# A change to a kernel

A Trainium2 kernel in raw Bass. Each change is traced through the code before it is run; then its result is given, and at the end why.

## The inputs

From the reference program:

~~~python
D_MODEL = 1024
BATCH = 1
SEQ = 256
DEPTH = 2
CTX_LEN = 256
GRID_W = 64
EPS = 1e-6
N_MOD = 9
D_FF = 2816
FNET_GROUPS = 4
FNET_GROUP_DIM = 128
FNET_DIM = FNET_GROUPS * FNET_GROUP_DIM
NA_HEADS = 8
NA_HEAD_DIM = 64
NA_DIM = NA_HEADS * NA_HEAD_DIM
NA_KH = 8
NA_KW = 16
AB_IN_DIM = FNET_DIM + 3 * NA_DIM
AB_OUT_DIM = FNET_DIM + NA_DIM
MLA_HEADS = 8
MLA_NOPE = 128
MLA_ROPE = 64
MLA_V = 128
MLA_Q_RANK = 384
MLA_KV_RANK = 128
MLA_IN_DIM = MLA_Q_RANK + MLA_KV_RANK + MLA_ROPE
ROPE_BASE = 10000.0
Q_BLOCK = 128
N_EVEN = (DEPTH + 1) // 2
N_ODD = DEPTH // 2
DEPTH_2 = 1
ATTN_GROUPS = ((128, 1), (512, 4), (2048, 16))
N_ATTN_GROUPS = 3
HEADS_PER_GROUP = 8
HEAD_DIM_A = 64
ATTN_GROUP_WIDTH = HEADS_PER_GROUP * HEAD_DIM_A
ATTN_QKV_WIDTH = N_ATTN_GROUPS * ATTN_GROUP_WIDTH
DN_HEADS = 8
DN_HEAD_DIM = 128
DN_WIDTH = DN_HEADS * DN_HEAD_DIM
CONV_WIDTH = 4
CHUNK = 64
N_EXPERT_GROUPS = 4
EXPERTS_PER_GROUP = 4
N_EXPERTS = N_EXPERT_GROUPS * EXPERTS_PER_GROUP
def setup_inputs(seed=0):
    out = dict(first_inputs(seed))
    for name, value in second_inputs(seed + 1).items():
        if name != "x":
            out[name + "_2"] = value
    return out
def setup_inputs(seed=0):
    import zlib
    import numpy as np
    out = dict(_drawn_inputs(seed))
    spreads = {}
    factors = {'norm_g': 3.672,
     'ab_rpb': 8.0,
     'mla_g_q': 8.0,
     'mla_g_kv': 8.0,
     'q_norm_2': 5.176,
     'k_norm_2': 8.0,
     'dn_out_norm_2': 2.88,
     'b_router_group_2': 5.364,
     'b_router_expert_2': 8.0,
     'norm_ple_2': 18.278}
    for name, (base, spread) in spreads.items():
        noise = np.random.default_rng([zlib.crc32(name.encode()), seed]).standard_normal(out[name].shape)
        drawn = base * np.exp(spread * noise) if base else spread * noise
        out[name] = __import__('jax').numpy.asarray(drawn.astype(out[name].dtype))
    for name, factor in factors.items():
        out[name] = (out[name] * factor).astype(out[name].dtype)
    return out
~~~

## The kernel

This version passes the check below. Parts that the changes do not touch are left out, as marked.

~~~python
from contextlib import ExitStack, contextmanager
import numpy as np
import concourse.bass as bass
from concourse import mybir
F32 = mybir.dt.float32
F32R = mybir.dt.float32r
ALU = mybir.AluOpType
ACT = mybir.ActivationFunctionType
AX = mybir.AxisListType
P = 128
D = 1024
KT = D // P
SEQ = 256
TOK = 2 * SEQ
QT = SEQ // P
# ... lines 16 to 20 left out
NEG = -1e30
# ... lines 22 to 46 left out
FIRST, COUNT, READS = {}, {}, {}
# ... lines 48 to 84 left out
def host_constants():
    i = np.arange(P)
    eye = np.eye(P)
    half = (i[:, None] // 64 == i[None, :] // 64).astype(float)
# ... lines 89 to 109 left out
    add = [np.where(o, 0.0, NEG) for o in ok]
# ... lines 111 to 113 left out
    up = np.where(i[None, :] >= i[:, None], 0.0, NEG)
# ... lines 115 to 129 left out
def chunk_maker(inputs):
# ... lines 131 to 139 left out
    def up(g, u):
# ... lines 141 to 181 left out
def host_inputs(inputs):
    f = {k: np.asarray(v) for k, v in inputs.items()}
    cols = lambda v: v.reshape(-1, P).T
# ... lines 185 to 199 left out
    bias = np.where(inside, f["ab_rpb"][0][:, ri, ci], np.float32(NEG))
    bias = bias.reshape(8, QT, P, SEQ).transpose(2, 0, 1, 3)
    tall = lambda w: w.reshape(KT, P, -1).transpose(1, 0, 2).reshape(P, -1)
    w_small = np.concatenate([tall(f["w_in_2"][0][:, 8704:8720]), tall(np.concatenate(
# ... lines 204 to 206 left out
    out.update(params=np.concatenate([params[n] for n, _ in PARAMS], 1), x_t=x, bias=bias,
               ple=feat(f["p_2"][0, 0]), w_small=w_small)
    return {k: np.ascontiguousarray(v) for k, v in out.items()}
PHASES = ["ada", "ffn0", "mixer_a", "ffn1", "ffn2", "mla", "ffn3", "final", "attn_b", "delta", "merge", "moe", "ple"]
def build_program(nc, dram, out, last_phase="ple"):
    ctx = ExitStack()
    phases = PHASES[:PHASES.index(last_phase) + 1]
    with ctx:
        def sb(name, shape, dt=F32):
            return ctx.enter_context(nc.sbuf_tensor(name, shape, dt))
        def sem(name):
            return ctx.enter_context(nc.semaphore(name))
        x = sb("x", [P, KT, TOK])
        raw = [sb(f"raw{s}", [P, UNIT]) for s in range(SLOTS)]
        whi = [sb(f"whi{s}", [P, UNIT], F32R) for s in range(SLOTS)]
        wlo = [sb(f"wlo{s}", [P, UNIT], F32R) for s in range(SLOTS)]
        H = KT * TOK
        A = FF_TILES * TOK
        h_at = nc.sbuf_base
        h_all = sb("h_all", [P, 2 * H], F32R)
        a_at = nc.sbuf_base
        a_all = sb("a_all", [P, 2 * A], F32R)
        assert h_at % 32 == 0 and a_at == h_at + 8 * H and nc.sbuf_base == a_at + 8 * A
        base = sb("base", [P, 3 * P])
        par = sb("par", [P, NPAR])
        gbuf = [sb(f"gbuf{j}", [P, TOK]) for j in range(2)]
        std = [sb(f"std{j}", [P, TOK]) for j in range(2)]
        sqb = gbuf
        small_hi, small_lo = sb("small_hi", [P, 288], F32R), sb("small_lo", [P, 288], F32R)
# ... lines 236 to 242 stand in the diff
        hwork = nc.alloc_sbuf_tensor_at("hwork", [P, 2 * H], F32, offset=h_at)
        def W(at, *shape):
            n = int(np.prod(shape))
            return view(work[:, at:at + n], shape)
        def R(at, *shape):
            n = int(np.prod(shape))
            return view(a_all[:, at:at + n], shape)
        def view(ap, shape):
            if len(shape) == 1:
                return ap
            if len(shape) == 2:
                return ap.rearrange("p (a b) -> p a b", a=shape[0])
            return ap.rearrange("p (a b c) -> p a b c", a=shape[0], b=shape[1])
        h_hi, h_lo = (view(h_all[:, j * H:(j + 1) * H], (KT, TOK)) for j in range(2))
# ... lines 257 to 263 left out
        lin = ctx.enter_context(nc.psum_tensor("lin", [P, 4, 512], F32))
# ... lines 265 to 268 left out
        units_done = sem("units_done")
        lin_read = [sem(f"lin_read{b}") for b in range(4)]
# ... lines 271 to 273 left out
        def S(name):
            if name not in made:
                made[name] = sem(name)
            return made[name]
        A_U, A_Q, A_K, A_V = (j * 2048 for j in range(4))
        A_DFT, A_BIAS, A_FV, A_P, A_PT, A_CAT = 8192, 9472, 13568, 14592, 15616, 16640
        M_CQ, M_CKV, M_KR, M_QR = 0, 768, 1280, 1792
        M_CQH, M_CQL, M_CKH, M_CKL = 2816, 3584, 4352, 4864
        M_KRR, M_QRR, M_QN, M_KN, M_V, M_P, M_PT, M_ROPE, M_O = (
            5376, 5888, 6912, 8960, 13056, 17152, 18176, 19200, 19840)
        B_QK, B_V, B_BANDS, B_P, B_PT, B_OA = 0, 6144, 9216, 10368, 11904, 13440
        OA_HI, OA_LO = 20480, 21504
        D_CV, D_Z, D_A, D_T, D_TT, D_Q1, D_AT, D_TMP = 0, 6144, 8192, 10240, 12288, 14336, 16384, 18432
        C_GATE, C_M, C_MH, C_ML, OB_HI, OB_LO = 10240, 14336, 16384, 18432, 0, 2048
        h_wide = view(hwork[:, 0:H], (KT, TOK))
        def delta_table(n):
            return h_wide[:, n // 2, SEQ + (n % 2) * P:SEQ + (n % 2 + 1) * P]
        def softmax_items(kind):
            items = []
            for h in range(8):
                half, t2 = slice(64 * (h % 2), 64 * (h % 2) + 64), h // 2
                for qt in range(QT):
                    q0 = qt * P
                    if kind == "window":
                        q, k, v = W(A_Q, 4, TOK), W(A_K, 4, TOK), W(A_V, 4, 512)
                        bias = W(A_BIAS, 8, QT * SEQ)[:, h, qt * SEQ:(qt + 1) * SEQ]
# ... lines 300 to 346 left out
        NORMS = {
            "ffn0": (0, TOK, "load"), "mixer_a": (1, TOK, "down0"), "ffn1": (2, TOK, "ab_out"),
            "ffn2": (3, TOK, "down1"), "mla": (4, TOK, "down2"), "ffn3": (5, SEQ, "mla_o"),
            "final": (6, SEQ, "down3"), "attn_b": (7, SEQ, "final"), "moe": (8, SEQ, "b_out"),
            "ple": (9, SEQ, "exp_down"),
        }
        def squares_of(phase):
            return W(4096, KT, TOK) if NORMS[phase][2] in ("ab_out", "mla_o", "b_out") else h_wide
        def norm_gain(phase, k, s):
            if phase in ("ffn0", "mixer_a", "ffn1", "ffn2", "mla", "ffn3"):
# ... lines 357 to 362 stand in the diff
            return 12 if stage.startswith("down") else 16 if stage == "exp_down" else 4
        def width(stage, j):
            return 6 * P if stage.startswith("down") and j % 3 == 2 else SIZES[stage]
        beta, alpha, minus_abs, soft, decay_rate, gate = (
            view(small[:, 32:48], (2, 8)), view(small[:, 48:64], (2, 8)), view(small[:, 64:80], (2, 8)),
            view(small[:, 80:96], (2, 8)), small[:, 96:104], view(small[:, 112:128], (2, 8)))
        cum, minus_cum, tail, grown, minus_grown = (
            view(small[:, 128:144], (2, 8)), view(small[:, 144:160], (2, 8)), small[:, 160:168],
            small[:, 168:176], small[:, 176:184])
        v_rows = view(hwork[:, H:2 * H], (KT, TOK))[:, :, SEQ:TOK]
# ... lines 373 to 379 left out
        def scalar_delta(act, group_norm):
            with act.Fori(0, 6) as i:
                for j in range(4):
                    act.wait_ge(lin_read[j], i + READS["b_conv"][j] + 1)
                    act.activation(wide(W(D_CV, 24, SEQ)[:, bass.ds(i * 4 + j, 1)]), gbuf[j % 2][:, 0:SEQ], ACT.Silu)\
                        .then_inc(S("conv_done"), 1)
            with act.Fori(0, 2) as i:
                for j in range(4):
                    act.wait_ge(units_done, i * 4 + FIRST["b_z"] + j + 1)
                    act.activation(wide(W(D_Z, 8, SEQ)[:, bass.ds(i * 4 + j, 1)]), lin[:, j, 0:SEQ], ACT.Silu)\
                        .then_inc(lin_read[j], 1)
# ... lines 391 to 410 left out
            for m in range(4 * LEVELS):
# ... lines 412 to 414 left out
                act.activation(W(D_Q1, 2, 512)[:, m % 2], lin[:, m % 2], ACT.Copy).then_inc(S("q1_read"), 1)
            act.wait_ge(S("delta_o_read"), 4)
            group_norm("delta_out")
        def vector_delta(dve, own, link, parts, begin, through, split, group_norm):
            def conv_turn(i, j):
# ... lines 420 to 425 left out
                dve.wait_ge(units_done, i * 4 + FIRST["b_conv"] + j + 1)
# ... lines 427 to 433 left out
                ins.then_inc(lin_read[j], 1)
# ... lines 435 to 450 left out
            dve.tensor_tensor(tail, pair[0][:, 1, 16:24], cum[:, 0], ALU.subtract).then_inc(S("cum_ready"), 1)
            dve.wait_ge(S("grown_ready"), 1)
            link(dve.scalar_tensor_tensor(minus_grown, grown, -1.0, beta[:, 1], ALU.mult, ALU.mult))
            for r in range(6):
                dve.wait_ge(S("turn_full"), r + 1)
                for c in range(4):
                    h, n = (2 * r + c // 2, c % 2) if r < 4 else (4 * (r - 4) + c, 0)
                    dst = v_rows[:, h, n * P:(n + 1) * P] if r < 4 else k_tail[:, h]
# ... lines 459 to 461 left out
            dve.wait_ge(S("delta_tables_in"), 16)
# ... lines 463 to 536 left out
        def vector_moe(dve, own, link):
# ... lines 538 to 540 left out
            dve.wait_ge(S("desc_in"), 16)
# ... lines 542 to 553 left out
            dve.tensor_tensor(r_exp, gl, b4(gmax), ALU.subtract).then_inc(S("router_step"), 1)
# ... lines 555 to 565 left out
            dve.tensor_tensor(e2, m2, m1, ALU.subtract).then_inc(S("router_step"), 1)
# ... lines 567 to 580 left out
        def load_unit(sp, stage, i, j):
# ... lines 582 to 587 left out
            elif FIRST[stage] < SPLIT0 or (isinstance(i, int) and u < SPLIT0 + SLOTS):
                sp.wait_ge(units_done, u - SLOTS + 1)
# ... lines 590 to 611 left out
        INNER = {"up0": 0, "up1": FF_TILES, "up2": 2 * FF_TILES, "up3": 3 * FF_TILES, "exp_up": 4 * FF_TILES}
        PHASE_STAGES = {
            "ada": ["ada"], "ffn0": ["up0", "down0"], "mixer_a": ["ab_uqk", "ab_v", "ab_out"],
            "ffn1": ["up1", "down1"], "ffn2": ["up2", "down2"],
            "mla": ["mla_in", "mla_uq", "mla_uk", "mla_uv", "mla_o"], "ffn3": ["up3", "down3"], "final": [],
            "attn_b": ["b_qk", "b_v"], "delta": ["b_conv", "b_z", ], "merge": ["b_gates", "branch_a", "branch_b", "b_out"],
            "moe": ["exp_up", "exp_down"], "ple": ["ple_gate", "ple_w"],
        }
        @block.sync
        def _(sp):
            for name, dst in (("params", par[:, :]), ("c_base", base[:, :])):
                sp.dma_start(dst, dram[name]).then_inc(S("params_in"), 16)
            sp.dma_start(x[:, :, :], dram["x_t"]).then_inc(S("x_in"), 16)
            for ph in phases:
                for stage in PHASE_STAGES[ph]:
# ... lines 627 to 650 stand in the diff
            item = [0]
            group = [0]
            squares = [0]
            def done_here(ins):
                act.wait_ge(act_own, own.inc(ins))
            def norm(ph):
                n, cols, src = NORMS[ph]
                for k in range(KT):
                    if src == "load":
# ... lines 660 to 683 stand in the diff
                    act.wait_ge(units_done, i * 4 + FIRST[stage] + j + 1)
                    act.activation(place(i * 4 + j), lin[:, b, 0:cols], func, scale=scale).then_inc(lin_read[b], 1)
                n = COUNT[stage] // 4
                if n > 1:
# ... lines 688 to 693 left out
            def ffn(stage, cols):
                with act.Fori(0, COUNT[stage] // 4) as i:
                    for j in range(2):
                        g = 2 * j
                        act.wait_ge(units_done, i * 4 + FIRST[stage] + g + 1)
                        act.wait_ge(inner_ready, i * 2 + INNER[stage] + j + 1)
                        act.activation(gbuf[j][:, 0:cols], lin[:, g, 0:cols], ACT.Silu).then_inc(lin_read[g], 1)
            def group_norm(kind):
                items = group_norms(kind)
                buf = {}
                def square(n):
                    for src in items[n][0]:
# ... lines 706 to 708 left out
                        act.activation(sqb[q % 2][:, 0:src.shape[1]], src, ACT.Square).then_inc(S("group_sq"), 1)
                        squares[0] += 1
                def root(n):
                    sources, _, inv, _ = items[n]
                    cols = sources[0].shape[1]
                    g = group[0]
                    act.wait_ge(S("group_summed"), buf[n])
# ... lines 716 to 722 stand in the diff
                for n in range(len(items) + 1):
                    if n < len(items):
                        square(n)
                        buf[n] = squares[0]
                    if n:
                        root(n - 1)
            def softmaxes(kind, p_at, pt_at, p_len):
                items = softmax_items(kind)
                N = len(items)
                for t in range(N + 1):
                    if t < N:
# ... lines 734 to 738 left out
                        act.activation(W(p_at, 2, p_len)[:, t % 2, 0:cols], pair[t % 2].rearrange("p a b -> p (a b)")[:, 0:cols],
                                       ACT.Exp, bias=small[:, 16 + n % 2:17 + n % 2], scale=scale,
                                       accum_out=small[:, 18 + n % 2:19 + n % 2]).then_inc(S("exp_ready"), 1)
                    if t:
# ... lines 743 to 746 left out
                        act.activation(W(pt_at, 2, p_len)[:, (t - 1) % 2, 0:cols],
                                       lin.rearrange("p a b -> p (a b)")[:, 0:cols], ACT.Copy)\
# ... lines 749 to 751 left out
            act.activation(cond[:, :, :], view(P_("cond"), (KT, 2)), ACT.Silu).then_inc(S("cond_ready"), 1)
            row = W(0, 2, 512)
            with act.Fori(0, 18) as i:
                for j in range(2):
                    act.wait_ge(units_done, i * 8 + 4 * j + 4)
                    act.wait_ge(S("ada_turned"), i * 2 + j + 1)
                    act.activation(row[0:2, j, :], lin[0:2, j, :], ACT.Copy).then_inc(lin_read[j], 1)
            for ph in phases:
# ... lines 760 to 763 left out
                if ph == "mixer_a":
                    copy_out("ab_uqk", TOK, lambda j: W(A_U, 12, TOK)[:, bass.ds(j, 1)].rearrange("p a t -> p (a t)"))
                    for b in range(4):
                        act.wait_ge(units_done, FIRST["ab_v"] + 4)
                        act.activation(W(A_V, 4, 512)[:, b], lin[:, b], ACT.Copy).then_inc(lin_read[b], 1)
# ... lines 769 to 775 left out
                if ph == "mla":
                    for j in range(5):
                        act.wait_ge(units_done, FIRST["mla_in"] + j + 1)
                        cols = SEQ if j < 3 else TOK
                        dst = W(M_CQ, 3, SEQ)[:, j] if j < 3 else W(M_CKV if j == 3 else M_KR, TOK)
                        act.activation(dst, lin[:, j % 4, 0:cols], ACT.Copy).then_inc(lin_read[j % 4], 1)
                    act.wait_ge(lin_read[0], READS["mla_in end"][0])
                    act.wait_ge(lin_read[3], READS["mla_in end"][3])
                    group_norm("mla")
                    for n in range(12):
                        act.wait_ge(units_done, FIRST["mla_uq"] + n // 2 + 1)
                        dst = W(M_QN, 8, SEQ)[:, n] if n < 8 else W(M_QR, 4, SEQ)[:, n - 8]
                        act.activation(dst, lin[:, n % 4, 0:SEQ], ACT.Copy).then_inc(lin_read[n % 4], 1)
                    for n in range(8):
                        act.wait_ge(units_done, FIRST["mla_uk"] + n // 4 + 1)
                        act.activation(W(M_KN, 8, TOK)[:, n], lin[:, n % 4], ACT.Copy).then_inc(lin_read[n % 4], 1)
                    for n in range(8):
                        act.wait_ge(units_done, FIRST["mla_uv"] + n // 4 + 1)
                        act.activation(W(M_V, 4, 1024)[:, n % 4, (n // 4) * 512:(n // 4 + 1) * 512], lin[:, n % 4],
                                       ACT.Copy).then_inc(lin_read[n % 4], 1)
                    softmaxes("mla", M_P, M_PT, 512)
                if ph == "attn_b":
                    copy_out("b_qk", SEQ, lambda j: W(B_QK, 24, SEQ)[:, bass.ds(j, 1)].rearrange("p a t -> p (a t)"))
                    for nb in range(3):
                        for tt in range(2):
                            b = 2 * (nb % 2) + tt
                            act.wait_ge(units_done, FIRST["b_v"] + 4 * nb + 4)
                            act.activation(W(B_V, QT, 1536)[:, tt, nb * 512:(nb + 1) * 512], lin[:, b], ACT.Copy)\
                                .then_inc(lin_read[b], 1)
# ... lines 805 to 819 left out
            act.dma_start(out, x[:, :, 0:out.shape[2]]).then_inc(S("out_done"), 16)
            act.wait_ge(S("out_done"), 16)
        @block.vector
        def _(dve):
            own = Tally(vec)
            item, group = [0], [0]
            def link(ins):
                dve.wait_ge(vec, own.inc(ins))
            def split(stage, i, j):
# ... lines 829 to 833 left out
                dve.wait_ge(units_done, u - SLOTS + 1)
# ... lines 835 to 862 left out
            def parts(hi, lo, src, sem_):
                link(dve.tensor_copy(hi, src))
                dve.tensor_tensor(lo, src, hi.bitcast(F32), ALU.subtract).then_inc(sem_, 1)
            def norm(ph):
# ... lines 867 to 892 stand in the diff
                experts = stage == "exp_up"
                dve.wait_ge(units_done, i * 4 + FIRST[stage] + j + 1)
                dve.wait_ge(lin_read[j - 1], i + READS[stage][j - 1] + 1)
                g = gbuf[p][:, 0:cols]
# ... lines 897 to 900 left out
                dve.tensor_tensor(g, g, lin[:, j, 0:cols], ALU.mult).then_inc(lin_read[j], 1)
                dve.wait_ge(lin_read[j], i + READS[stage][j] + 1)
                hi, lo = (e_hi, e_lo) if experts else (a_hi, a_lo)
                at = lambda v: (v[:, t, 0:cols] if isinstance(t, int)
                                else v[:, bass.ds(t, 1), 0:cols].rearrange("p a t -> p (a t)"))
                link(dve.tensor_copy(at(hi), g))
                dve.tensor_tensor(at(lo), g, at(hi).bitcast(F32), ALU.subtract).then_inc(inner_ready, 1)
            def ffn_up(stage, cols):
# ... lines 909 to 913 left out
                through(stage, expert_turn if stage == "exp_up" else ffn_turn)
            def add_to_x(stage, j_unit, d, b, nth, scale_of, cols):
                dve.wait_ge(units_done, j_unit + 1)
# ... lines 917 to 923 left out
                ins.then_inc(lin_read[b], 1)
# ... lines 925 to 955 left out
            def softmaxes(kind, p_at, p_len):
                items = softmax_items(kind)
                N = len(items)
                for t in range(N + 2):
                    if t < N:
# ... lines 961 to 965 left out
                        m = small[:, 16 + n % 2:17 + n % 2]
                        link(dve.tensor_reduce(m, pair[t % 2].rearrange("p a b -> p (a b)")[:, 0:cols], AX.X, ALU.max))
                        dve.tensor_scalar(m, m, -scale, None, ALU.mult).then_inc(S("max_ready"), 1)
                    if 1 <= t <= N:
                        n, cols = item[0] + t - 1, items[t - 1][1]
                        dve.wait_ge(S("exp_ready"), n + 1)
                        r = small[:, 20 + n % 2:21 + n % 2]
                        link(dve.reciprocal(r, small[:, 18 + n % 2:19 + n % 2]))
                        p = W(p_at, 2, p_len)[:, (t - 1) % 2, 0:cols]
                        dve.tensor_scalar(p, p, r, None, ALU.mult).then_inc(S("probs_ready"), 1)
                    if t >= 2:
                        n, (_, _, _, _, dst, rows) = item[0] + t - 2, items[t - 2]
                        dve.wait_ge(S("o_full"), n + 1)
# ... lines 979 to 984 stand in the diff
            dve.sem_inc(inner_ready, 2)
            dve.sem_inc(S("mods_copied"), 2)
            flat = mods.rearrange("p a b -> p (a b)")
            with dve.Fori(0, 18) as i:
# ... lines 989 to 993 left out
            link(dve.tensor_tensor(mods[:, :, :], mods[:, :, :], P_("ada_b").unsqueeze(2).broadcast_to([P, 144, 2]), ALU.add))
            for layer in range(2):
                for n, m in enumerate((1, 4, 7)):
                    r = layer * 72 + m * 8
                    g = P_("norm_g")[:, (layer * 3 + n) * 8:(layer * 3 + n) * 8 + 8].unsqueeze(2).broadcast_to([P, 8, 2])
                    link(dve.scalar_tensor_tensor(gains[:, layer * 3 + n], mods[:, r:r + 8, :], 1.0, g, ALU.add, ALU.mult))
                for m in (2, 8):
                    r = layer * 72 + m * 8
                    link(dve.tensor_scalar(mods[:, r:r + 8, :], mods[:, r:r + 8, :], 0.5, None, ALU.mult))
            for ph in phases:
                if ph.startswith("ffn"):
                    n = ph[3]
                    layer, m, cols = int(n) // 2, (2, 8)[int(n) % 2], TOK if ph != "ffn3" else SEQ
                    begin("up" + n)
                    norm(ph)
                    ffn_up("up" + n, cols)
                    begin("down" + n)
                    down("down" + n, cols, layer, m)
                if ph == "mixer_a":
# ... lines 1013 to 1018 left out
                    for b in range(4):
                        dve.wait_ge(lin_read[b], READS["ab_v end"][b])
# ... lines 1021 to 1032 left out
                if ph == "mla":
# ... lines 1034 to 1045 left out
                    dve.wait_ge(S("rope_in"), 16)
                    rope = W(M_ROPE, 640)
                    cos, sin = rope[:, P:P + SEQ], rope[:, P + SEQ:P + 2 * SEQ]
                    for b in range(4):
                        dve.wait_ge(lin_read[b], READS["mla_uq end"][b])
                    link(dve.tensor_copy(W(M_KRR, TOK)[:, SEQ:TOK], W(M_KR, TOK)[:, SEQ:TOK]))
                    for n in range(5):
                        src = W(M_QR, 4, SEQ)[:, n] if n < 4 else W(M_KR, TOK)[:, 0:SEQ]
                        dst = W(M_QRR, 4, SEQ)[:, n] if n < 4 else W(M_KRR, TOK)[:, 0:SEQ]
# ... lines 1055 to 1058 left out
                        dve.tensor_tensor(dst, dst, src, ALU.add).then_inc(S("rope_done"), 1)
# ... lines 1060 to 1066 left out
                if ph == "attn_b":
                    begin("b_qk")
                    norm(ph)
                    dve.wait_ge(S("w_small_in"), 16)
# ... lines 1071 to 1080 left out
                if ph == "merge":
# ... lines 1082 to 1084 left out
                    for b in range(4):
                        dve.wait_ge(lin_read[b], READS["b_gates end"][b])
                    for n in range(8):
# ... lines 1088 to 1091 left out
                        dve.wait_ge(units_done, FIRST["branch_a"] + n // 2 + 1)
                        dve.tensor_tensor(W(C_M, 8, SEQ)[:, n], lin[:, n % 4, 0:SEQ], W(C_GATE, 16, SEQ)[:, n], ALU.mult)\
                            .then_inc(lin_read[n % 4], 1)
                    for n in range(8):
                        if n + LOOK < 8:
                            split("branch_b", (n + LOOK) // 4, (n + LOOK) % 4)
                        dve.wait_ge(units_done, FIRST["branch_b"] + n + 1)
                        t = W(C_GATE, 16, SEQ)[:, 8 + n]
                        dve.tensor_tensor(t, lin[:, n % 4, 0:SEQ], t, ALU.mult).then_inc(lin_read[n % 4], 1)
                        dve.wait_ge(lin_read[n % 4], READS["branch_b"][n % 4] + n // 4 + 1)
                        m = W(C_M, 8, SEQ)[:, n]
                        link(dve.tensor_tensor(m, m, t, ALU.add))
                    begin("b_out")
                    parts(R(C_MH, 2048), R(C_ML, 2048), W(C_M, 2048), S("merged_ready"))
                    out_stage("b_out", SEQ)
                if ph == "moe":
                    begin("exp_up")
                    norm(ph)
                    vector_moe(dve, own, link)
                    ffn_up("exp_up", SEQ)
                    begin("exp_down")
                    down("exp_down", SEQ)
                if ph == "ple":
# ... lines 1115 to 1120 stand in the diff
                            split("ple_gate", (j + LOOK) // 4, (j + LOOK) % 4)
                    begin("ple_w")
                    for b in range(4):
                        dve.wait_ge(lin_read[b], READS["ple_gate end"][b])
                    for n in range(8):
                        dve.wait_ge(units_done, FIRST["ple_w"] + n // 4 + 1)
                        t = W(8192, 8, SEQ)[:, n]
                        dve.tensor_tensor(t, lin[:, n % 4, 0:SEQ], t, ALU.mult).then_inc(lin_read[n % 4], 1)
                        dve.wait_ge(lin_read[n % 4], READS["ple_w"][n % 4] + n // 4 + 1)
                        link(dve.tensor_tensor(x[:, n, 0:SEQ], x[:, n, 0:SEQ], t, ALU.add))
            link(dve.tensor_copy(small[:, 22:23], eps[:, :]))
            dve.sem_inc(S("x_final"), 1)
        @block.tensor
        def _(pe):
            item, group, squares = [0], [0], [0]
            def ready(stage, i, j):
                pe.wait_ge(weights_split, i * body(stage) + (FIRST[stage] + j - SPLIT0 + 1))
# ... lines 1138 to 1145 stand in the diff
                    ins = pe.matmul(out_, b, hi[n], start=False, stop=stop and n == len(cols) - 1)
                return ins
            def streamed(out_, slot, c0, c1, hi, lo, start, stop):
                a, b = whi[slot][:, c0:c1], wlo[slot][:, c0:c1]
                pe.matmul(out_, hi, a, start=start, stop=False)
                pe.matmul(out_, hi, b, start=False, stop=False)
                return pe.matmul(out_, lo, a, start=False, stop=stop)
            def norm(ph):
                n, cols, _ = NORMS[ph]
                for k in range(KT):
# ... lines 1156 to 1166 stand in the diff
                        for j in range(4):
                            one(i, j)
                else:
                    for i in range(n):
                        for j in range(4):
                            one(i, j)
                return n, rest
# ... lines 1174 to 1181 stand in the diff
                with pe.Fori(0, 2) as i:
                    for d in range(4):
                        bank_free(down_, d, i)
                        for j in range(per):
                            slot = ready(down_, i, d * per + j)
                            ks = list(range(8 * j, min(total, 8 * j + 8)))
                            if d == 0:
# ... lines 1189 to 1195 stand in the diff
                    g = group[0]
                    cols = sources[0].shape[1]
                    if g >= 2:
                        pe.wait_ge(S("group_std"), g - 1)
# ... lines 1200 to 1206 left out
            def softmaxes(kind, p_at, pt_at, p_len):
                items = softmax_items(kind)
                N = len(items)
                for t in range(N + 2):
                    if t < N:
# ... lines 1212 to 1217 left out
                        for q, (a, b, lhs, rhs) in enumerate(ops):
                            new = a // 512 not in seen
                            seen.add(a // 512)
# ... lines 1221 to 1257 left out
            with pe.Fori(0, 18) as i:
                for j in range(2):
                    bank_free("ada", j, i)
                    for q in range(4):
                        u = 4 * j + q
                        pe.wait_ge(raw_loaded[q], (i * 2 + j + 1) * 16)
                        for kk in range(2):
                            ins = pe.matmul(lin[0:2, j, :], cond[:, 2 * q + kk, :], raw[q][:, kk * 512:(kk + 1) * 512],
                                            start=q + kk == 0, stop=q + kk == 4)
                        ins.then_inc(units_done, 1)
                for j in range(2):
                    pe.wait_ge(lin_read[j], i + READS["ada"][j] + 1)
# ... lines 1270 to 1274 left out
            for ph in phases:
                if ph in NORMS:
                    norm(ph)
                if ph.startswith("ffn"):
# ... lines 1279 to 1286 stand in the diff
                            if j == 0:
                                bank_free("ab_v", tt, 0)
                            for kk in range(2):
                                k = 2 * j + kk
                                t = slice(tt * P, (tt + 1) * P)
                                ins = streamed(lin[:, tt], slot, kk * 512, kk * 512 + 512, h_hi[:, k, t], h_lo[:, k, t],
                                               k == 0, k == KT - 1)
                        ins.then_inc(units_done, 1)
                    for b in range(4):
                        pe.wait_ge(lin_read[b], READS["ab_v end"][b])
                    pe.wait_ge(S("dft_in"), 16)
                    dft = W(A_DFT, 1280)
# ... lines 1299 to 1320 left out
                    pe.wait_ge(S("bias_in"), 16)
                    pe.wait_ge(S("na_q_ready"), 1)
                    pe.wait_ge(S("dft_outer_read"), 8)
                    softmaxes("window", A_P, A_PT, 512)
                    softmaxes("context", A_P, A_PT, 512)
# ... lines 1326 to 1337 stand in the diff
                    cq = [[R(at, 3, SEQ)[:, k] for k in range(3)] for at in (M_CQH, M_CQL)]
                    for j in range(6):
                        slot = ready("mla_uq", 0, j)
                        for half in range(2):
                            n = 2 * j + half
                            bank_free("mla_uq", n % 4, n // 4)
                            ins = stationary(lin[:, n % 4, 0:SEQ], slot, range(3 * half, 3 * half + 3), cq[0], cq[1], True, True)
                        ins.then_inc(units_done, 1)
                    ck = [R(at, TOK) for at in (M_CKH, M_CKL)]
                    for n in range(8):
                        if n % 4 == 0:
                            slot = ready("mla_uk", 0, n // 4)
                        bank_free("mla_uk", n % 4, n // 4)
                        ins = stationary(lin[:, n % 4], slot, [n % 4], [ck[0]], [ck[1]], True, True)
                        if n % 4 == 3:
                            ins.then_inc(units_done, 1)
                    for n in range(8):
                        if n % 4 == 0:
                            slot = ready("mla_uv", 0, n // 4)
                        bank_free("mla_uv", n % 4, n // 4)
                        t = slice((n % 4) * P, (n % 4 + 1) * P)
                        ins = streamed(lin[:, n % 4], slot, 0, 512, ck[0][:, t], ck[1][:, t], True, True)
                        if n % 4 == 3:
                            ins.then_inc(units_done, 1)
                    pe.wait_ge(S("rope_in"), 16)
                    for b in range(4):
                        pe.wait_ge(lin_read[b], READS["mla_uv end"][b])
                    for n in range(5):
# ... lines 1366 to 1368 left out
                        pe.matmul(pair[0][:, n % 2, 0:SEQ], W(M_ROPE, 640)[:, 0:P], src, start=True, stop=True)\
                            .then_inc(S("rotated"), 1)
                    pe.wait_ge(S("rope_done"), 5)
                    softmaxes("mla", M_P, M_PT, 512)
# ... lines 1373 to 1380 stand in the diff
                            for tt in range(QT):
                                b = 2 * (nb % 2) + tt
                                if j == 0:
                                    bank_free("b_v", b, nb // 2)
                                for kk in range(2):
                                    k = 2 * j + kk
                                    t = slice(tt * P, (tt + 1) * P)
                                    ins = streamed(lin[:, b], slot, kk * 512, kk * 512 + 512, h_hi[:, k, t], h_lo[:, k, t],
                                                   k == 0, k == KT - 1)
                            ins.then_inc(units_done, 1)
                    group_norm("qk")
                    pe.wait_ge(S("group_done"), 14)
                    pe.wait_ge(S("bands_in"), 16)
                    for b in range(4):
                        pe.wait_ge(lin_read[b], READS["b_v end"][b])
                    softmaxes("banded", B_P, B_PT, 768)
                if ph == "delta":
                    pe.wait_ge(S("oa_ready"), 1)
                    panels("b_conv", tiles(h_hi, SEQ), tiles(h_lo, SEQ))
                    panels("b_z", tiles(h_hi, SEQ), tiles(h_lo, SEQ))
# ... lines 1401 to 1404 left out
                    pe.wait_ge(S("delta_tables_in"), 16)
# ... lines 1406 to 1461 left out
                    for s_ in range(8):
# ... lines 1463 to 1465 left out
                        for c in range(4):
# ... lines 1467 to 1469 left out
                            ins = pe.matmul(lin[:, 2 * (step % 2) + hb, c * P:(c + 1) * P], lhs, rhs, start=True, stop=True)
# ... lines 1471 to 1481 left out
                if ph == "merge":
                    panels("b_gates", tiles(h_hi, SEQ), tiles(h_lo, SEQ))
                    for n in range(8):
                        if n % 2 == 0:
                            slot = ready("branch_a", 0, n // 2)
                        bank_free("branch_a", n % 4, n // 4)
                        oa = [[R(at, 4, SEQ)[:, k] for k in range(4)] for at in (OA_HI, OA_LO)]
                        ins = stationary(lin[:, n % 4, 0:SEQ], slot, range(4 * (n % 2), 4 * (n % 2) + 4), oa[0], oa[1], True, True)
                        if n % 2:
                            ins.then_inc(units_done, 1)
                    pe.wait_ge(S("ob_ready"), 1)
                    panels("branch_b", tiles(R(OB_HI, 8, SEQ), SEQ), tiles(R(OB_LO, 8, SEQ), SEQ))
# ... lines 1494 to 1500 stand in the diff
                        if j >= 2:
                            pe.wait_ge(S("comb_read"), j - 1)
                        for e in (2 * j, 2 * j + 1):
                            for tt in range(QT):
                                at = (e % 2) * SEQ + tt * P
                                ins = pe.matmul(pair[1][:, j % 2, at:at + P], combine[:, tt, e:e + 1].to_broadcast([P, P]), ident,
                                                start=True, stop=True)
# ... lines 1508 to 1515 stand in the diff
                        if n % 4 == 0:
                            slot = ready("ple_w", 0, n // 4)
                        bank_free("ple_w", n % 4, n // 4)
                        ins = stationary(lin[:, n % 4, 0:SEQ], slot, range(2 * (n % 4), 2 * (n % 4) + 2), pl[0], pl[1], True, True)
                        if n % 4 == 3:
                            ins.then_inc(units_done, 1)
    return nc
def kernel(**inputs):
# ... lines 1524 to 1527 left out
    dram = {n: nc.dram_tensor(n, a.shape, mybir.dt.from_np(a.dtype), kind="ExternalInput").ap() for n, a in arrays.items()}
    out = nc.dram_tensor("out", (P, KT, SEQ), F32, kind="ExternalOutput").ap()
    build_program(nc, dram, out)
# ... lines 1531 to 1533 left out
~~~

## The check

Each version is built for the chip and then run in the instruction-level simulator with its race detector on. The run must end, and the outputs must be finite and agree with the reference within bounds. A version can fail by a data race, a semaphore race, a deadlock, NaN or inf, wrong values, a read of memory that it has not written, or a refusal by the build. The simulator fills memory that was never written with NaN and refuses most reads of bytes that still belong to an earlier tile. The race detector takes semaphore waits and drains, with what follows from them, as order. Queue order serves between TensorE's matmuls and transposes, except in the row-tile case below; on another engine it does not order a compute instruction's write after an earlier compute instruction's read, whatever the distance. It also counts as data races, when nothing orders them, two engines on one PSUM bank and 32-partition quadrant, reads included; two matmuls from different row tiles of one tiling mode into one bank and quadrant; and two Pool instructions in which different Q7 cores both read or both write the same 16 partitions, the cores being counted from each operand's start partition. A wait on an engine's compute instruction covers its earlier compute instructions. Most reads of SBUF or PSUM bytes last written under another tensor's name are refused, padding included.

## Change 1, to the kernel above

~~~diff
--- before.py
+++ after.py
@@ -236,7 +236,7 @@
         mods = sb("mods", [P, 2 * N_MOD * KT, 2])
         gains = sb("gains", [P, 6, KT, 2])
         cond = sb("cond", [P, KT, 2])
-        eps = sb("eps", [P, 1])
+        eps, zero = sb("eps", [P, 1]), sb("zero", [P, 1])
         small = sb("small", [P, 512])
         ident, ones, half_ones = base[:, 0:P], base[:, P:2 * P], base[:, 2 * P:3 * P]
         work = nc.alloc_sbuf_tensor_at("work", [P, 2 * A], F32, offset=a_at)
@@ -357,6 +357,8 @@
                 return gains[:, NORMS[phase][0], k, s:s + 1]
             name = {"final": "final_g", "attn_b": "norm_mix", "moe": "norm_ffn", "ple": "norm_ple"}[phase]
             return P_(name)[:, k:k + 1]
+        def norm_shift(n, k, s):
+            return mod(n // 3, (0, 3, 6)[n % 3], k, s) if n < 6 else zero[:, :]
         def mod(layer, m, k, s):
             return mods[:, layer * 72 + m * 8 + k, s:s + 1]
         def body(stage):
@@ -627,24 +629,25 @@
                     load_stage(sp, stage)
         @block.gpsimd
         def _(pool):
-            if "mixer_a" in phases:
-                pool.wait_ge(lin_read[3], READS["down0 end"][3])
-                pool.dma_start(W(A_DFT, 1280), dram["c_dft"]).then_inc(S("dft_in"), 16)
-                pool.dma_start(W(A_BIAS, 4096), dram["bias"].rearrange("p a b c -> p (a b c)")).then_inc(S("bias_in"), 16)
-            if "mla" in phases:
-                pool.wait_ge(lin_read[3], READS["down2 end"][3])
-                pool.dma_start(W(M_ROPE, 640), dram["c_rope"]).then_inc(S("rope_in"), 16)
-            if "attn_b" in phases:
-                pool.wait_ge(lin_read[3], READS["down3 end"][3])
-                pool.dma_start(W(B_BANDS, 1152), dram["c_bands"]).then_inc(S("bands_in"), 16)
-                pool.dma_start(W(OA_HI, 288), dram["w_small"]).then_inc(S("w_small_in"), 16)
-                pool.wait_ge(S("h_ready"), 2 * 7 + 1)
-                pool.dma_start(h_wide[:, 0:5, SEQ:TOK], dram["c_delta"].rearrange("p (a b) -> p a b", a=5))\
-                    .then_inc(S("delta_tables_in"), 16)
-                pool.dma_start(small[:, 0:4], dram["c_desc"]).then_inc(S("desc_in"), 16)
-            if "ple" in phases:
-                pool.wait_ge(lin_read[3], READS["exp_down end"][3])
-                pool.dma_start(W(20480, QT, SEQ), dram["ple"]).then_inc(S("ple_in"), 16)
+            for ph in phases:
+                if ph == "mixer_a":
+                    pool.wait_ge(lin_read[3], READS["down0 end"][3])
+                    pool.dma_start(W(A_DFT, 1280), dram["c_dft"]).then_inc(S("dft_in"), 16)
+                    pool.dma_start(W(A_BIAS, 4096), dram["bias"].rearrange("p a b c -> p (a b c)")).then_inc(S("bias_in"), 16)
+                if ph == "mla":
+                    pool.wait_ge(lin_read[3], READS["down2 end"][3])
+                    pool.dma_start(W(M_ROPE, 640), dram["c_rope"]).then_inc(S("rope_in"), 16)
+                if ph == "attn_b":
+                    pool.wait_ge(lin_read[3], READS["down3 end"][3])
+                    pool.dma_start(W(B_BANDS, 1152), dram["c_bands"]).then_inc(S("bands_in"), 16)
+                    pool.dma_start(W(OA_HI, 288), dram["w_small"]).then_inc(S("w_small_in"), 16)
+                    pool.dma_start(small[:, 0:4], dram["c_desc"]).then_inc(S("desc_in"), 16)
+                if ph == "ple":
+                    pool.wait_ge(lin_read[3], READS["exp_down end"][3])
+                    pool.dma_start(W(20480, QT, SEQ), dram["ple"]).then_inc(S("ple_in"), 16)
+                    pool.wait_ge(S("h_ready"), 8 * 7 + 1)
+                    pool.dma_start(h_wide[:, 0:5, SEQ:TOK], dram["c_delta"].rearrange("p (a b) -> p a b", a=5))\
+                        .then_inc(S("delta_tables_in"), 16)
         @block.scalar
         def _(act):
             own = Tally(act_own)
@@ -660,24 +663,20 @@
                         if k == 0:
                             act.wait_ge(S("x_in"), 16)
                     elif src == "final":
-                        if k % 4 == 0:
-                            act.wait_ge(S("h_ready"), 2 * 6 + k // 4 + 1)
+                        act.wait_ge(S("h_ready"), 8 * 6 + k + 1)
                     else:
                         act.wait_ge(lin_read[k % 4], READS[src][k % 4] + k // 4 + 1)
                     act.activation(squares_of(ph)[:, k, 0:cols], x[:, k, 0:cols], ACT.Square).then_inc(S("sq_ready"), 1)
                 act.wait_ge(S("sums_done"), n + 1)
                 act.activation(std[0][:, 0:cols], norm_bank[:, 0:cols], ACT.Sqrt, scale=1 / D, bias=eps[:, :])\
                     .then_inc(S("std_ready"), 1)
-                if n < 6:
-                    layer, m = n // 3, (0, 3, 6)[n % 3]
-                    for k in range(KT):
-                        if k % 4 == 0:
-                            act.wait_ge(S("h_scaled"), 2 * n + k // 4 + 1)
-                        for s in range(cols // SEQ):
-                            v = W(0, KT, TOK)[:, k, s * SEQ:(s + 1) * SEQ]
-                            ins = act.activation(v, v, ACT.Identity, bias=mod(layer, m, k, s))
-                        if k % 4 == 3:
-                            ins.then_inc(S("h_shifted"), 1)
+                for k in range(KT if ph != "final" else 0):
+                    act.wait_ge(S("h_scaled"), 8 * n + k + 1 - (8 if n > 6 else 0))
+                    for s in range(cols // SEQ):
+                        t = slice(s * SEQ, (s + 1) * SEQ)
+                        ins = act.activation(h_hi[:, k, t], W(0, KT, TOK)[:, k, t], ACT.Identity,
+                                             bias=norm_shift(n, k, s))
+                    ins.then_inc(S("h_hi_ready"), 1)
             def copy_out(stage, cols, place, func=ACT.Copy, scale=1.0, wait=None):
                 def one(i, j):
                     b = j % 4
@@ -716,7 +715,7 @@
                     if g >= 2:
                         act.wait_ge(S("group_done"), g - 1)
                     else:
-                        act.wait_ge(S("h_ready"), 2 * NORMS["mla"][0] + 2)
+                        act.wait_ge(S("h_ready"), 8 * NORMS["mla"][0] + 8)
                     act.activation(std[g % 2][:, 0:cols], pair[1][:, g % 2, 0:cols], ACT.Sqrt, scale=inv, bias=eps[:, :])\
                         .then_inc(S("group_std"), 1)
                     group[0] += 1
@@ -867,26 +866,22 @@
                 n, cols, _ = NORMS[ph]
                 dve.wait_ge(S("std_ready"), n + 1)
                 link(dve.reciprocal(std[1][:, 0:cols], std[0][:, 0:cols]))
-                for half in range(2):
-                    for k in range(4 * half, 4 * half + 4):
+                for t in range(KT + 2 if ph != "final" else KT):
+                    if t < KT:
                         for s in range(cols // SEQ):
-                            t = slice(s * SEQ, (s + 1) * SEQ)
-                            dst = x[:, k, t] if ph == "final" else W(0, KT, TOK)[:, k, t]
-                            ins = dve.scalar_tensor_tensor(dst, x[:, k, t], norm_gain(ph, k, s), std[1][:, t],
+                            c = slice(s * SEQ, (s + 1) * SEQ)
+                            dst = x[:, t, c] if ph == "final" else W(0, KT, TOK)[:, t, c]
+                            ins = dve.scalar_tensor_tensor(dst, x[:, t, c], norm_gain(ph, t, s), std[1][:, c],
                                                            ALU.mult, ALU.mult)
-                    if ph == "final":
+                        ins.then_inc(S("h_ready" if ph == "final" else "h_scaled"), 1)
+                    if t >= 2:
+                        k = t - 2
+                        dve.wait_ge(S("h_hi_ready"), 8 * n + k + 1 - (8 if n > 6 else 0))
+                        for s in range(cols // SEQ):
+                            c = slice(s * SEQ, (s + 1) * SEQ)
+                            ins = dve.scalar_tensor_tensor(h_lo[:, k, c], W(0, KT, TOK)[:, k, c], norm_shift(n, k, s),
+                                                           h_hi[:, k, c].bitcast(F32), ALU.add, ALU.subtract)
                         ins.then_inc(S("h_ready"), 1)
-                    elif n < 6:
-                        ins.then_inc(S("h_scaled"), 1)
-                    else:
-                        link(ins)
-                if ph == "final":
-                    return
-                for half in range(2):
-                    k = slice(4 * half, 4 * half + 4)
-                    if n < 6:
-                        dve.wait_ge(S("h_shifted"), 2 * n + half + 1)
-                    parts(h_hi[:, k, 0:cols], h_lo[:, k, 0:cols], W(0, KT, TOK)[:, k, 0:cols], S("h_ready"))
             def inner(stage, cols, i, j):
                 p = j // 2
                 t = i * 2 + p
@@ -979,6 +974,7 @@
                         dve.tensor_copy(dst, lin[rows, 2 + (t - 2) % 2, 0:P]).then_inc(S("o_read"), 1)
                 item[0] += N
                 dve.wait_ge(S("o_read"), item[0])
+            dve.memset(zero[:, :], 0.0)
             link(dve.memset(eps[:, :], EPS))
             for b in range(4):
                 dve.sem_inc(lin_read[b], 1)
@@ -1115,6 +1111,7 @@
                     begin("ple_gate")
                     norm(ph)
                     dve.wait_ge(S("ple_in"), 16)
+                    dve.wait_ge(S("h_ready"), 8 * NORMS[ph][0] + 8)
                     parts(R(0, 512), R(512, 512), W(20480, 512), S("ple_split"))
                     for j in range(8):
                         if j + LOOK < 8:
@@ -1138,8 +1135,10 @@
                 return (FIRST[stage] + j) % SLOTS
             def bank_free(stage, b, nth):
                 pe.wait_ge(lin_read[b], nth + READS[stage][b])
-            def stationary(out_, slot, cols, hi, lo, start, stop):
+            def stationary(out_, slot, cols, hi, lo, start, stop, norm_of=None):
                 for n, c in enumerate(cols):
+                    if norm_of:
+                        pe.wait_ge(S("h_ready"), 8 * NORMS[norm_of][0] + n + 1)
                     a, b = whi[slot][:, c * P:(c + 1) * P], wlo[slot][:, c * P:(c + 1) * P]
                     pe.matmul(out_, a, hi[n], start=start and n == 0, stop=False)
                     pe.matmul(out_, a, lo[n], start=False, stop=False)
@@ -1156,11 +1155,12 @@
                     pe.wait_ge(S("sq_ready"), n * KT + k + 1)
                     ins = pe.matmul(norm_bank[:, 0:cols], ones, squares_of(ph)[:, k, 0:cols], start=k == 0, stop=k == KT - 1)
                 ins.then_inc(S("sums_done"), 1)
-            def panels(stage, hi, lo):
+            def panels(stage, hi, lo, norm_of=None):
                 def one(i, j):
                     slot = ready(stage, i, j)
                     bank_free(stage, j % 4, i)
-                    stationary(lin[:, j % 4, 0:hi[0].shape[1]], slot, range(KT), hi, lo, True, True).then_inc(units_done, 1)
+                    stationary(lin[:, j % 4, 0:hi[0].shape[1]], slot, range(KT), hi, lo, True, True,
+                               norm_of if j == 0 else None).then_inc(units_done, 1)
                 n, rest = divmod(COUNT[stage], 4)
                 if n > 1:
                     with pe.Fori(0, n) as i:
@@ -1174,8 +1174,7 @@
             def tiles(v, cols):
                 return [v[:, k, 0:cols] for k in range(KT)]
             def ffn(up, down_, cols):
-                pe.wait_ge(S("h_ready"), H_READY[up])
-                panels(up, tiles(h_hi, cols), tiles(h_lo, cols))
+                panels(up, tiles(h_hi, cols), tiles(h_lo, cols), NORM_OF[up])
                 hi, lo = (e_hi, e_lo) if up == "exp_up" else (a_hi, a_lo)
                 total = EXP_TILES if up == "exp_up" else FF_TILES
                 per = COUNT[down_] // KT
@@ -1189,7 +1188,7 @@
                                 pe.wait_ge(inner_ready, INNER[up] + ks[-1] + 1 + 2)
                             stationary(lin[:, d, 0:cols], slot, range(len(ks)), [hi[:, k, 0:cols] for k in ks],
                                        [lo[:, k, 0:cols] for k in ks], j == 0, j == per - 1).then_inc(units_done, 1)
-            H_READY = {"up0": 2, "up1": 6, "up2": 8, "up3": 12, "exp_up": 18}
+            NORM_OF = {"up0": "ffn0", "up1": "ffn1", "up2": "ffn2", "up3": "ffn3", "exp_up": "moe"}
             def group_norm(kind):
                 items = group_norms(kind)
                 for sources, mat, _, _ in items:
@@ -1279,8 +1278,7 @@
                     n = ph[3]
                     ffn("up" + n, "down" + n, SEQ if n == "3" else TOK)
                 if ph == "mixer_a":
-                    pe.wait_ge(S("h_ready"), 4)
-                    panels("ab_uqk", tiles(h_hi, TOK), tiles(h_lo, TOK))
+                    panels("ab_uqk", tiles(h_hi, TOK), tiles(h_lo, TOK), ph)
                     for j in range(4):
                         slot = ready("ab_v", 0, j)
                         for tt in range(4):
@@ -1326,12 +1324,12 @@
                     pe.wait_ge(S("cat_ready"), 2)
                     panels("ab_out", tiles(h_hi, TOK), tiles(h_lo, TOK))
                 if ph == "mla":
-                    pe.wait_ge(S("h_ready"), 10)
                     for j in range(5):
                         cols = SEQ if j < 3 else TOK
                         slot = ready("mla_in", 0, j)
                         bank_free("mla_in", j % 4, j // 4)
-                        stationary(lin[:, j % 4, 0:cols], slot, range(KT), tiles(h_hi, cols), tiles(h_lo, cols), True, True)\
+                        stationary(lin[:, j % 4, 0:cols], slot, range(KT), tiles(h_hi, cols), tiles(h_lo, cols), True, True,
+                                   ph if j == 0 else None)\
                             .then_inc(units_done, 1)
                     group_norm("mla")
                     pe.wait_ge(S("latents_ready"), 2)
@@ -1373,8 +1371,7 @@
                     pe.wait_ge(S("cat_ready"), 4)
                     panels("mla_o", tiles(h_hi, SEQ), tiles(h_lo, SEQ))
                 if ph == "attn_b":
-                    pe.wait_ge(S("h_ready"), 16)
-                    panels("b_qk", tiles(h_hi, SEQ), tiles(h_lo, SEQ))
+                    panels("b_qk", tiles(h_hi, SEQ), tiles(h_lo, SEQ), ph)
                     for nb in range(3):
                         for j in range(4):
                             slot = ready("b_v", 0, 4 * nb + j)
@@ -1494,7 +1491,7 @@
                     pe.wait_ge(S("merged_ready"), 1)
                     panels("b_out", tiles(R(C_MH, 8, SEQ), SEQ), tiles(R(C_ML, 8, SEQ), SEQ))
                 if ph == "moe":
-                    pe.wait_ge(S("h_ready"), 18)
+                    pe.wait_ge(S("h_ready"), 8 * NORMS[ph][0] + 8)
                     small_product(pair[0][:, 0], 8 * 16, 20, S("logits_full"))
                     pe.wait_ge(S("combine_ready"), 1)
                     for j in range(8):
@@ -1508,8 +1505,7 @@
                         ins.then_inc(S("comb_full"), 1)
                     ffn("exp_up", "exp_down", SEQ)
                 if ph == "ple":
-                    pe.wait_ge(S("h_ready"), 20)
-                    panels("ple_gate", tiles(h_hi, SEQ), tiles(h_lo, SEQ))
+                    panels("ple_gate", tiles(h_hi, SEQ), tiles(h_lo, SEQ), ph)
                     pe.wait_ge(S("ple_split"), 1)
                     pl = [[R(at, 2, SEQ)[:, k] for k in range(2)] for at in (0, 512)]
                     for n in range(8):
~~~

### Trace

1. Hunks in order.
- Allocation: new `zero` [P,1] beside `eps`, 4 bytes per partition.
- `norm_shift`: a `mods` column for n < 6, else `zero`.
- Pool: the block of `if`s becomes a loop over `phases`. The `c_desc` load stays under `attn_b`. The `c_delta` load into `h_wide[:, 0:5, SEQ:TOK]`, which signals `delta_tables_in`, now stands under `ple`.
- Scalar norm: ACT writes `h_hi` per k; waits on `h_scaled`, increments `h_hi_ready`; the `final` wait is per tile.
- Scalar `root`: the mla threshold on `h_ready` becomes 40.
- Vector norm: skewed loop of KT+2 turns, writing W(0) and `h_lo`; `h_scaled` and `h_ready` count per tile.
- Vector start: memset of `zero`. Vector ple: extra wait on `h_ready`.
- Tensor: `stationary` and `panels` take `norm_of`; ffn, mixer_a, mla, attn_b, moe and ple thresholds are rescaled.

2. `zero`. Written by `dve.memset(zero[:, :], 0.0)`, next to `link(dve.memset(eps[:, :], EPS))`. The link waits for the eps memset, and a wait on an engine's compute instruction covers its earlier compute instructions, so the zero memset is complete on DVE. ACT first reads `zero` at n = 7, behind `h_scaled`, which DVE raises much later. The bias is a [P,1] SBUF operand, legal for an ACTIVATE. Closed.

3. Semaphore counts. Does the skipped `final` shift a count wrongly? `h_ready` gains 8 per norm, `final` included: n = 0 gives 1..8, n = 4 gives 33..40, n = 6 gives 49..56, n = 7 gives 57..64, n = 9 gives 73..80. `h_scaled` and `h_hi_ready` skip n = 6: n = 5 ends at 48 and n = 7 must start at 49. The wait `8 * n + k + 1 - (8 if n > 6 else 0)` at n = 7, k = 0 is 49; at n = 9, k = 7 it is 72, the total of nine norms. The attn_b square wait `8 * 6 + k + 1` is 49 at k = 0, met by the final tile 0. Each of the three has a single incrementing engine. The counts agree.

4. The skewed DVE loop. Trip t = 0 writes W tile 0 and raises `h_scaled` to 1. Trip 1 raises 2. Trip 2 writes tile 2, then waits `h_hi_ready` >= 1; ACT raised that after `h_scaled` >= 1 and its copy. Trips 8 and 9 write nothing to W and finish `h_lo` tiles 6 and 7. No cycle: ACT needs only `h_scaled` k+1, raised two trips ahead. The `h_lo` read of W tile k follows DVE's own write through `h_scaled` then `h_hi_ready`. The [P,1] shift and the two tensor inputs all cover the partitions from 0, so start quadrants agree. The arithmetic W + shift − hi gives the low part of the value that `h_hi` rounds. Sound.

5. `h_hi` over squares. Could ACT overwrite `h_wide` squares that TensorE still reads, since `hwork` sits at `h_at`? ACT waits `sums_done` >= n + 1 before the Sqrt, and that increment sits on the last sum matmul; TensorE matmuls complete in program order, as the Trainium skill's TensorE page states. The same wait covers earlier matmuls on the old `h_hi` and `h_lo`. DVE's `h_lo` write comes after `h_hi_ready`, hence after the same point. Closed.

6. Readers on TensorE. `panels(..., ph)` waits at j = 0 for `8 * NORMS[norm_of][0] + n + 1` with n = 0..7, so the eighth wait of the first unit is at the full tile count. Later units follow in the TensorE queue. Inside `pe.Fori`, i = 1 repeats satisfied waits. mla_in does the same at j = 0. moe waits 72 before `small_product`, covering all eight tiles of n = 8. `ab_v` and `b_v` follow their panels. Closed.

7. W(0) reuse. In the ffn phases the region is overwritten next by ffn inner writes to `a_hi`; in mixer_a, mla and attn_b by ACT's copies, behind `units_done`. DVE's last `h_lo` read is not linked, but inner waits `units_done` for the stage, which needs TensorE past the eighth `h_ready`. In ple, `parts(R(0, 512), ...)` would overwrite W(0) straight after the norm; the added `dve.wait_ge(S("h_ready"), 8 * NORMS[ph][0] + 8)` is 80 and completes the read. Closed.

8. Pool loop. Phase order is ..., `attn_b`, `delta`, `merge`, `moe`, `ple`. Under `attn_b` Pool issues bands, w_small and desc. Loop turns for `delta`, `merge` and `moe` issue nothing. At `ple`, Pool runs `pool.wait_ge(lin_read[3], READS["exp_down end"][3])`, then the `ple` load, then `h_ready` >= 57, and only then the `c_delta` DMA. Who consumes `delta_tables_in`? The vector code has `dve.wait_ge(S("delta_tables_in"), 16)` in `vector_delta`, and the tensor code has `pe.wait_ge(S("delta_tables_in"), 16)` in the `delta` phase. Is there another increment of that semaphore? The old one was under `attn_b` and is removed; the printed replacement is the only one.

9. Can `lin_read[3]` reach the exp_down end without delta finishing? exp_down's bank reads are made by DVE: `down("exp_down", SEQ)` in phase `moe`, with `add_to_x` ending in `ins.then_inc(lin_read[b], 1)`. DVE reaches that only after `vector_delta`, whose wait for the tables comes first on the DVE queue. TensorE cannot make exp_down's units either, because its own delta wait stands before `merge` and `moe`. ACT can add reads of b_conv and b_z, which belong to delta and lie before the exp_down end in the count. The threshold is therefore out of reach while DVE and TensorE stand at delta.

10. The cycle: DVE (delta) waits for `delta_tables_in` = 16; Pool issues that DMA after `lin_read[3]` passes the exp_down end; that count needs DVE past delta. No schedule avoids it, as Pool's queue order puts the DMA behind the wait. ACT, whose delta work waits on `delta_o_read`, stops too, so the output DMA is never issued.

11. Remaining places. The `c_desc` load into `small[:, 0:4]` moves ahead of the old `h_ready` wait; the printed uses of `small` start at column 16, and other users of 0:4 lie in left-out lines. The mla `root` threshold 40 equals the end of n = 4. `NORM_OF` names match the norm phases.

12. Weighing. The norm pipeline through attn_b closes at each count and each overwrite, so nothing printed should fail before delta. The certain fault, on every schedule, is the cycle through `delta_tables_in`. The expected outcome is a hang in the delta phase, with DVE and TensorE waiting for tables that Pool has queued behind the end of exp_down.

Verdict before the run: it deadlocks (chance of passing: 2 in 100).

### Result

The version deadlocked.

~~~text
DeadlockException: Deadlock detected!
simulate(): machine quiescent with 48 timeline(s) still parked — deadlock:
  core 0 I-11056: parked on SemWait { wait: SyncWait { sync_type: semaphore, id: 126, ant_name: Some("sq_ready"), wait_mode: sem_ge_imm, wait_value: Some(60), wait_reg: None }, receive_overhead_ns: 29 }
  core 0 I-14145: parked on SemWait { wait: SyncWait { sync_type: semaphore, id: 104, ant_name: Some("weights_split"), wait_mode: sem_ge_reg, wait_value: None, wait_reg: Some("SP_tmp_994") }, receive_overhead_ns: 0 }
  core 0 I-1601: parked on SemWait { wait: SyncWait { sync_type: semaphore, id: 109, ant_name: Some("lin_read3"), wait_mode: sem_ge_imm, wait_value: Some(112), wait_reg: None }, receive_overhead_ns: 8 }
  core 0 I-2436: parked on SemWait { wait: SyncWait { sync_type: semaphore, id: 122, ant_name: Some("h_ready"), wait_mode: sem_ge_imm, wait_value: Some(52), wait_reg: None }, receive_overhead_ns: 8 }
[cut]
~~~

## Trying a fix

The printed part (it is cut) shows `sq_ready` 60 = 8 * 7 + 4 on TensorE and `h_ready` 52 = 8 * 6 + 3 + 1 on ACT: both stand at tile 3 of the attn_b norm. In `final`, DVE raises `h_ready` at t = 0, 1 and 2, to 51, then the ungated `if t >= 2:` waits for `h_hi_ready` 49. ACT skips `final`, so that count stays 48. The change set this off by dropping the return for `final`; step 4 missed it. The low-part branch must exclude `final`. Behind it stands the cycle of step 10; the `lin_read3` wait for 112 is likely Pool's wait for the end of exp_down. The `c_delta` load must be issued under `attn_b`, and before `c_desc`, as before the change.

~~~diff
--- before.py
+++ after.py
@@ -642,11 +642,11 @@
                     pool.dma_start(W(B_BANDS, 1152), dram["c_bands"]).then_inc(S("bands_in"), 16)
                     pool.dma_start(W(OA_HI, 288), dram["w_small"]).then_inc(S("w_small_in"), 16)
+                    pool.wait_ge(S("h_ready"), 8 * 7 + 1)
+                    pool.dma_start(h_wide[:, 0:5, SEQ:TOK], dram["c_delta"].rearrange("p (a b) -> p a b", a=5))\
+                        .then_inc(S("delta_tables_in"), 16)
                     pool.dma_start(small[:, 0:4], dram["c_desc"]).then_inc(S("desc_in"), 16)
                 if ph == "ple":
                     pool.wait_ge(lin_read[3], READS["exp_down end"][3])
                     pool.dma_start(W(20480, QT, SEQ), dram["ple"]).then_inc(S("ple_in"), 16)
-                    pool.wait_ge(S("h_ready"), 8 * 7 + 1)
-                    pool.dma_start(h_wide[:, 0:5, SEQ:TOK], dram["c_delta"].rearrange("p (a b) -> p a b", a=5))\
-                        .then_inc(S("delta_tables_in"), 16)
         @block.scalar
         def _(act):
@@ -875,5 +875,5 @@
                                                            ALU.mult, ALU.mult)
                         ins.then_inc(S("h_ready" if ph == "final" else "h_scaled"), 1)
-                    if t >= 2:
+                    if t >= 2 and ph != "final":
                         k = t - 2
                         dve.wait_ge(S("h_hi_ready"), 8 * n + k + 1 - (8 if n > 6 else 0))
~~~

With `final` excluded, DVE runs its eight turns and `h_ready` reaches 56; attn_b then raises `h_hi_ready` from 48 as the formula expects. Pool gets 57 from attn_b's first low tile and issues the tables before delta needs them; they fill columns SEQ:TOK, which attn_b's `h_hi` writes leave alone. The remaining risk is a race in left-out lines of the later phases, which the hang kept from running. That risk looks small against the closed counts. Chance of passing: 88 in 100.

The patched version passed the check.

The pass confirms the two edits together; neither was tested alone, and the patched version was not run on a chip. The patch cures the fault and keeps the per-tile pipeline. It also takes back the early issue of the `c_desc` load. "must be issued under `attn_b`, and before `c_desc`" is stricter than the printed code: the `c_delta` load has to stand ahead of Pool's wait for the end of exp_down, and a turn for `delta` in Pool's loop would do that too. No printed line requires that order of the two loads. The reading of the `lin_read3` wait guessed at `READS` values in left-out lines.

## Why change 1 failed

A wait never ends if an increment that it still needs can come only after the wait itself; this comes from the code. `h_hi_ready` stands at 48, and its next increment is ScalarE's in attn_b, after `h_ready` 52 and `h_scaled` 49, which VectorE would raise only behind its wait for 49. Before the change, `if ph == "final": return` kept VectorE out of the low-part code.

The second fault's rule: a DMA queued behind a wait is never issued if that count needs the DMA's own reader to have passed its wait for the DMA. The old place under `attn_b` guarded it.

The Trainium skill's page on debugging hangs names unsatisfiable semaphore waits as a cause, so a chip would hang too; not run.

The trace in hindsight. The outcome was forecast rightly, but from a cause that the run does not reach. The cycle through `delta_tables_in` (steps 8 to 10, 12) is real in the printed code, but the run stops earlier, in `final`; the patched version has neither fault.

Step 3, "n = 6 gives 49..56" and "The counts agree": neither holds in the failing version, where `final` is cut short.

Step 4, "No cycle: ACT needs only `h_scaled` k+1": in `final` ScalarE's loop has zero trips, while VectorE still waits at t = 2.

Step 12, "The norm pipeline through attn_b closes at each count" and "nothing printed should fail before delta": `final` fails first. "with DVE and TensorE waiting for tables": TensorE waits for `sq_ready`, and VectorE, by the code (its line is not in the printed part of the message), for `h_hi_ready`.

Step 9, "ACT can add reads of b_conv and b_z": for b_conv ScalarE only waits on `lin_read[j]`, and the printed increment `ins.then_inc(lin_read[j], 1)` is VectorE's; the slip does not change the cycle. Step 9 rests partly on left-out `READS` values, and the failing run does not test its cycle.

To carry over. When a skewed loop gives one phase fewer trips and no producer, test every guard inside the body for that phase, and compare its wait with the increments the other engine makes before and during that phase.
